# A change to a kernel

A Trainium2 kernel in raw Bass. Each change is traced through the code before it is run; then its result is given, and at the end why.

## The inputs

From the reference program:

~~~python
D_MODEL = 1024
BATCH = 1
SEQ = 256
DEPTH = 2
CHUNK = 64
GDN_HEADS = 4
GDN_DK = 128
GDN_DV = 128
CONV_WIDTH = 4
SWA_HEADS = 8
SWA_KV_HEADS = 2
SWA_DH = 64
SWA_WINDOW = 128
SWA_ROT_DIM = SWA_DH // 4
ROPE_THETA = 500000.0
RET_HEADS = 4
RET_DK = 256
RET_DV = 512
RET_THETA = 10000.0
FFN_DENSE = 2816
N_EXPERTS = 8
TOP_K = 2
FFN_EXPERT = 3584
ALPHA = (2.0 * DEPTH) ** 0.25
BETA = (8.0 * DEPTH) ** -0.25
LN_EPS = 1e-5
NORM_EPS = 1e-6
MASK_VALUE = -1e30
A_QK = GDN_HEADS * GDN_DK
A_V = GDN_HEADS * GDN_DV
B_Q = SWA_HEADS * SWA_DH
B_KV = SWA_KV_HEADS * SWA_DH
EVEN_WIDTHS = (2 * A_QK + A_V, A_V, GDN_HEADS, GDN_HEADS, B_Q, B_KV, B_KV)
EVEN_PROJ = 2 * A_QK + 2 * A_V + 2 * GDN_HEADS + B_Q + 2 * B_KV
D_MIX_EVEN = A_V + B_Q
RET_QK = RET_HEADS * RET_DK
RET_V = RET_HEADS * RET_DV
ODD_WIDTHS = (RET_QK, RET_QK, RET_V, RET_V)
ODD_PROJ = 2 * RET_QK + 2 * RET_V
kernel_name = "hybrid_gdn_swa_retention_moe_block"
~~~

The reference program's inputs, by name, type and shape:

~~~text
x: float32 [1, 256, 1024]
c: float32 [1, 1024]
positions: int32 [1, 256]
cond_w: float32 [2, 1024, 6144]
cond_b: float32 [2, 6144]
ln_w: float32 [2, 2, 1024]
ln_b: float32 [2, 2, 1024]
ev_w_in: float32 [1, 1024, 2824]
ev_conv_w: float32 [1, 4, 1536]
ev_a_log: float32 [1, 4]
ev_dt_bias: float32 [1, 4]
ev_gdn_norm_w: float32 [1, 128]
ev_sinks: float32 [1, 8]
ev_w_out: float32 [1, 1024, 1024]
ffn_w_up: float32 [1, 1024, 5632]
ffn_w_down: float32 [1, 2816, 1024]
od_w_in: float32 [1, 1024, 6144]
od_gn_w: float32 [1, 2048]
od_w_out: float32 [1, 2048, 1024]
moe_w_router: float32 [1, 1024, 8]
moe_b_router: float32 [1, 8]
moe_w_up: float32 [1, 8, 1024, 7168]
moe_w_down: float32 [1, 8, 3584, 1024]
~~~

## The kernel

This version passes the check below. Parts that the changes do not touch are left out, as marked.

~~~python
from contextlib import ExitStack
import numpy as np
import concourse.bass as bass
from concourse import mybir
ALU = mybir.AluOpType
ACT = mybir.ActivationFunctionType
AX = mybir.AxisListType
F32 = mybir.dt.float32
F32R = mybir.dt.float32r
I32 = mybir.dt.int32
P = 128
D = 1024
SEQ = 256
NT = SEQ // P
KC = D // P
CHUNK = 64
GH, GD = 4, 128
# ... lines 18 to 21 left out
SH, SKV, SD = 8, 2, 64
SG = SH // SKV
SROT = SD // 8
RH, RK, RV = 4, 256, 512
FFN = 2816
NE = 8
FFE = 3584
UNIT = 4096
RING = 3
PIECE = UNIT // 2
# ... lines 32 to 77 left out
def psum_plan(plan):
    at, count, turn = {}, [0] * 8, 0
    def use(*key):
        nonlocal turn
        at[key] = (turn % 8, count[turn % 8])
        count[turn % 8] += 1
        turn += 1
    for key in plan:
# ... lines 86 to 132 stand in the diff
    o += [("hT", 1, i) for i in (2, 3, 0, 1)]
# ... lines 134 to 142 stand in the diff
        if h:
            o += [("cond", 1, OD_COND[h - 1])] + [("ret_y", h - 1, t) for t in range(NT)]
# ... lines 145 to 159 left out
def item_plan():
    at, count = {}, [0] * 8
    def use(bank, *key):
        at[key] = (bank, count[bank])
# ... lines 164 to 178 left out
class Steps:
    def __init__(self, eng, sem):
        self.eng, self.sem, self.n, self.base = eng, sem, 0, None
    def do(self, ins):
        ins.then_inc(self.sem, 1)
        self.n += 1
        return self.n
    def wait(self, n=None):
        n = self.n if n is None else n
        self.eng.wait_ge(self.sem, n if self.base is None else self.base + n)
    def then(self, ins):
        self.do(ins)
        self.wait()
# ... lines 192 to 200 left out
def trunk(nc, x, c, positions, cond_w, cond_b, ln_w, ln_b, ev_w_in, ev_conv_w, ev_a_log, ev_dt_bias,
# ... lines 202 to 209 left out
    with ExitStack() as ctx:
        def sb(name, shape, dt=F32):
            return ctx.enter_context(nc.sbuf_tensor(name, shape, dt))
        S = {n: ctx.enter_context(nc.semaphore(n)) for n in SEMS}
# ... lines 214 to 245 left out
        w_hi, eT_hi, w_lo, eT_lo, heT_hi, heT_lo = overlay(
# ... lines 247 to 251 left out
        def carver(region):
            at = [0]
# ... lines 254 to 266 left out
        def per_row(a, n):
            return a.unsqueeze(2).broadcast_to([P, a.shape[-1], n])
# ... lines 269 to 282 left out
        att_v, att_qT, att_kT = up(NT, SKV * SD), up(NT, SG, P), up(NT, P)
        th = lambda a: a.rearrange("p (n j) -> p n j", n=NTH)
        X, Y = th(norm[:, 0:1024]), th(norm[:, 1024:2048])
# ... lines 286 to 292 left out
        om = hs
# ... lines 294 to 297 left out
        scores = conv_flat[:, 0:3072].rearrange("p (b h k) -> p b h k", b=3, h=SH)
# ... lines 299 to 319 left out
        sinks, mx3, sm3, mx, es = low(SH), low(3, SH), low(3, SH), low(NT, SH), low(NT, SH)
# ... lines 321 to 345 left out
        units, landed, last_in, before = {}, [0] * RING, [None] * RING, {}
# ... lines 347 to 353 left out
        part_no, used, split_order = {}, {}, []
# ... lines 355 to 362 left out
        low_mark, n_low = {}, {"w_lo": 0, "w_lo_pool": 0}
        for k in split_order:
            sem = "w_lo_pool" if by_pool(k[:-1], k[-1]) else "w_lo"
            n_low[sem] += 1
            low_mark[k] = (sem, n_low[sem])
# ... lines 368 to 374 left out
        def part_read(eng, key):
            unit = key[:-1]
            if key in used:
                eng.wait_ge(S["piece_used"], used[key])
            elif unit in partial:
                eng.wait_ge(S["down_units"], partial.index(unit) + 1)
# ... lines 381 to 388 left out
        def slot_part(eng, key):
            _, w = weights(eng, *key[:-1])
            return part_view(w[:, key[-1] * PART:(key[-1] + 1) * PART], key)
        def part_buffer(key, low):
            return part_view(w_part[:, part_no[key] % BUFS, low], key)
        def parts_ahead(key):
            last = part_no[(*key, unit_parts(key) - 1)]
            return last + 1 if key == ("ev_in", 3) else min(last + 1 + BUFS, N_PARTS)
        SLOT_USES = N_UNITS // RING
        assert SLOT_USES * RING == N_UNITS
        BLOCKS = ((0, 0), (1, 0), (1, 1))
# ... lines 400 to 403 left out
        def to_fill(pe, *key):
            b, n = fills[key]
            if n:
                pe.wait_ge(bank_free[b], n)
            return banks[b], bank_full[b]
        def filled(eng, *key):
            b, n = fills[key]
            eng.wait_ge(bank_full[b], n + 1)
            return banks[b], bank_free[b]
        def taken(eng, *key):
            b, n = fills[key]
            eng.wait_ge(bank_free[b], n + 1)
# ... lines 416 to 430 left out
        def split(eng, sem, it, n):
            eng.wait_ge(S[sem], it * (2 * N_UNITS) + ({"w_hi": N_PARTS, "w_lo": n_low["w_lo"]}[sem] + n))
# ... lines 433 to 526 left out
        def _(pe):
            mm = nc.tensor.matmul
# ... lines 529 to 536 left out
            def cond(l, u):
                i = cond_n[0]
                cond_n[0] += 1
                bank, full = to_fill(pe, "cond", l, u)
                pe.wait_ge(S["cond_acc"], i + 1)
                mm(bank[:], ones, acc[:, i % 2], start=True, stop=True).then_inc(full, 1)
# ... lines 543 to 546 left out
            def turn(stage, waits, order=(0, 1, 2, 3)):
# ... lines 548 to 557 left out
            def part(*key):
                sem, count = low_mark[key]
# ... lines 560 to 582 left out
            for u in FIRST_COND:
# ... lines 584 to 586 left out
            for t in range(NT):
                for half in range(2):
# ... lines 589 to 595 stand in the diff
                    for i, (bank, full) in enumerate(outs):
                        for k in range(2):
                            kk = 2 * j + k
                            last = three(bank[:, 0:SEQ], [a[:, k, i * P:(i + 1) * P] for a in w],
                                         [a[:, kk] for a in (hT_hi, hT_lo)], kk == 0, kk == KC - 1)
                        if j == 3:
# ... lines 602 to 612 stand in the diff
                bank, full = to_fill(pe, "l2", i)
                mm(bank[:], ones, norm[:, 512 * i:512 * i + 512], start=True, stop=True).then_inc(full, 1)
            pe.wait_ge(S["g_rhs"], 1)
            for t in range(NT):
                bank, full = to_fill(pe, "g_row", t)
                mm(bank[:], ones, g_rhs[:, GH * t:GH * t + GH], start=True, stop=True).then_inc(full, 1)
            pe.wait_ge(S["b_rhs"], 1)
            for t in range(NT):
                bank, full = to_fill(pe, "b_row", t)
                mm(bank[:], ones, b_rhs[:, GH * t:GH * t + GH], start=True, stop=True).then_inc(full, 1)
            bank, full = to_fill(pe, "g_after")
            mm(bank[:, 0:NTH], cpart["after"], g_tok, start=True, stop=True).then_inc(full, 1)
# ... lines 625 to 647 left out
            for t in range(NT):
                bank, full = to_fill(pe, "att_T", t)
                for g in range(SG):
# ... lines 651 to 654 left out
            bank, full = to_fill(pe, "att_T", 2)
            for t in range(NT):
# ... lines 657 to 672 stand in the diff
                for h in range(GH):
# ... lines 674 to 679 stand in the diff
                    if l == 1:
                        taken(pe, "xt", t)
# ... lines 682 to 694 stand in the diff
                products(("u", t), Y, vb)
# ... lines 696 to 701 stand in the diff
                    bank, full = to_fill(pe, "prob_T", b, v)
                    for g in range(SG):
                        last = nc.tensor.transpose(bank[:, g * P:(g + 1) * P], scores[:, b, SG * v + g], ident)
                    last.then_inc(full, 1)
            for t in range(NT):
                mine = [b for b, (tq, _) in enumerate(BLOCKS) if tq == t]
                for b in mine:
                    for v in range(SKV):
                        taken(pe, "prob_T", b, v)
                bank, full = to_fill(pe, "pv", t)
                for h in range(SH):
                    for b in mine:
                        last = mm(bank[:, h * SD:(h + 1) * SD], pT[b][:, h],
# ... lines 715 to 720 stand in the diff
                else:
                    eng.wait_ge(S["v_first"], 1)
            for n in range(4):
                t, rows = n // 2, slice(CHUNK * (n % 2), CHUNK * (n % 2) + CHUNK)
                if n:
                    taken(pe, "w", t)
                    taken(pe, "kv", n - 1)
                    bank, full = to_fill(pe, "ws", n)
                    for h in range(GH):
                        last = mm(bank[:, h * P:(h + 1) * P], wT[:, GH * t + h], state[:, n, h], start=True, stop=True)
# ... lines 731 to 739 left out
            for t in range(NT):
# ... lines 741 to 744 left out
                for h in range(GH):
                    for c_ in range(2):
                        n, rows = 2 * t + c_, slice(CHUNK * c_, CHUNK * c_ + CHUNK)
# ... lines 748 to 753 left out
            turn(1, lambda half, t: taken(pe, "pv", t) if half else pe.wait_ge(S["mix_ready"], t + 1), (2, 3, 0, 1))
# ... lines 755 to 774 left out
            def ffn_turn(u):
                for t in range(NT):
                    taken(pe, "ffn_up", u, t)
                bank, full = to_fill(pe, "ffn_T", u)
# ... lines 779 to 781 left out
                                                   ff_a[:, u % 2, t, j * P:(j + 1) * P], ident)
                last.then_inc(full, 1)
# ... lines 784 to 797 stand in the diff
            def weighted_values(g):
                taken(pe, "ret_s", g)
                for t in range(NT):
                    taken(pe, "od_v", g, t)
                for t in range(NT):
                    bank, full = to_fill(pe, "ret_y", g, t)
                    for j in range(t + 1):
                        b0 = (0, P, 2 * P)[t + j]
                        last = mm(bank[:], r_s[:, b0:b0 + P], r_v[:, g % 2, j], start=(j == 0), stop=(j == t))
# ... lines 807 to 863 left out
            mm(bank[:, 2 * NE:3 * NE], ones, mask[1], start=False, stop=True).then_inc(full, 1)
# ... lines 865 to 875 left out
            def back(it):
                for h in range(2):
                    item_taken(pe, it, "down", h, ago=1)
                for i in range(4):
                    bank, full = item_to_fill(pe, it, "back", i)
                    mm(bank[:], pwT[:, i // 2], ye[:, i % 2], start=True, stop=True).then_inc(full, 1)
# ... lines 882 to 944 left out
        def _(act):
# ... lines 946 to 957 left out
            def cond(l, u):
                if l == 1:
                    if u < 10:
                        act.wait_ge(S["h_ready"], 8)
                    else:
                        act.wait_ge(S["ln_done"], 4)
                bank, free = filled(act, "cond", l, u)
                scale = 1.0 if u // 2 in (1, 4) else 0.0
                f(mod[:, 512 * u:512 * u + 512], bank[:], ACT.Copy, bias=scale).then_inc(free, 1)
# ... lines 967 to 976 left out
            at = [0]
            def split_to(end):
                for key in split_order[at[0]:end]:
                    n = part_no[key]
                    if n >= BUFS:
                        part_read(act, split_order[n - BUFS])
                    f(part_buffer(key, 0), slot_part(act, key), ACT.Copy).then_inc(S["w_hi"], 1)
                at[0] = max(at[0], end)
            def split_ahead(*key):
                split_to(parts_ahead(key))
# ... lines 987 to 992 left out
            for u in FIRST_COND:
                cond(0, u)
            turned(0)
            split_to(BUFS)
# ... lines 997 to 1008 stand in the diff
                f(att_qk[:, t, SH:], bank[:, 0:P].rearrange("p (h d) -> p h d", h=SKV), ACT.Copy).then_inc(S["k_raw"], 1)
                f(att_v[:, t], bank[:, P:2 * P], ACT.Copy).then_inc(free, 1)
            split_ahead("ev_in", 4)
            for t in range(NT):
                copy(("ev_in", 4, t), att_qk[:, t, 0:SH].rearrange("p (g v) d -> p g v d", v=SKV),
                     lambda b: b[:].rearrange("p (v g d) -> p g v d", v=SKV, g=SG))
            act.wait_ge(S["gates_in"], 32)
            act.wait_ge(S["gate_in"], 2)
# ... lines 1017 to 1023 stand in the diff
                copy(("ev_in", 3, t), zs[:, t], func=ACT.Silu)
            for name, lo in (("q_act", 0), ("k_act", GH), ("v_act", 2 * GH)):
                act.wait_ge(S["conv_done"], lo // GH + 1)
                f(conv_y[:, lo:lo + GH], conv_y[:, lo:lo + GH], ACT.Silu).then_inc(S[name], 1)
            for i, name in enumerate(("q_act", "k_act")):
# ... lines 1029 to 1043 left out
            for t in range(NT):
                copy(("xt", t), X[:, GH * t:GH * t + GH], heads)
            for t in range(NT):
                copy(("att_T", t), att_qT[:, t], heads)
            copy(("att_T", 2), att_kT, lambda b: b[:, 0:NT * P].rearrange("p (t j) -> p t j", t=NT))
# ... lines 1049 to 1068 stand in the diff
                act.wait_ge(S["ssq_ready"], t + 1)
                f(rstd_o[:, GH * t:GH * t + GH], ssq[:, GH * t:GH * t + GH], ACT.Sqrt, bias=eps_n,
                  scale=1.0 / GD).then_inc(S["o_rstd"], 1)
# ... lines 1072 to 1076 left out
            split_to(part_no["ev_out", 0, 0] + BUFS)
# ... lines 1078 to 1081 left out
            def ffn_turned(u):
                bank, _ = filled(act, "ffn_T", u)
                f(ffT_hi[:, 2 * u:2 * u + 2], bank[:].rearrange("p (j s) -> p j s", j=2), ACT.Copy) \
                    .then_inc(S["rows_hi"], 1)
            for u in range(FFN // 256):
                split_ahead("ffn_up", u)
                for t in range(NT):
                    if u >= 2:
                        taken(act, "ffn_up", u - 2, t)
# ... lines 1091 to 1102 stand in the diff
            deviations("resid_var", "resid_rstd", NT, eps_ln)
            turned(3)
            def turned_rows(g):
# ... lines 1106 to 1138 left out
            for half in range(2):
                f(w_hi[:, half], w[:, half * PIECE:(half + 1) * PIECE], ACT.Copy).then_inc(S["w_hi"], 1)
# ... lines 1141 to 1147 left out
            def item(it, late=0):
# ... lines 1149 to 1151 left out
                def split_unit(u):
                    w = slot_landed(act, it, u + late)
                    for half in range(2):
                        n = 2 * u + half
                        piece_read(act, it, n - 3)
                        f(w_hi[:, (n + 2 * late) % 3], w[:, half * PIECE:(half + 1) * PIECE], ACT.Copy) \
                            .then_inc(S["w_hi"], 1)
# ... lines 1159 to 1185 left out
        def _(dve):
# ... lines 1187 to 1202 left out
            V.wait()
# ... lines 1204 to 1215 left out
            def cond(l, u):
                i = cond_n[0]
                cond_n[0] += 1
                to = acc[:, i % 2]
                if i >= 2:
                    filled(dve, *cond_order[i - 2])
                _, w = weights(dve, "cond", l, u)
                w = w.rearrange("p (k n) -> p k n", k=KC)
                V.then(ts(to, w[:, 0], cT[:, 0:1], None, ALU.mult))
                for k in range(1, KC):
                    V.then(stt(to, w[:, k], cT[:, k:k + 1], to, ALU.mult, ALU.add))
                for j in range(4):
                    row = 48 * l + 4 * u + j
                    cols = slice(j * P, (j + 1) * P)
                    last = stt(to[0:96, cols], bias_rows[0:96], ident[0:96, row:row + 1], to[0:96, cols], ALU.mult, ALU.add)
                    if j < 3:
                        V.do(last)
                last.then_inc(S["cond_acc"], 1)
            def modulate(l, shift):
                for half in range(2):
# ... lines 1236 to 1241 left out
                    V.wait()
                    for t in range(NT):
                        tt(hs[:, t, cols], hs[:, t, cols], mod[:, a:a + 512], ALU.add).then_inc(S["h_ready"], 1)
            def turned(stage, order=(0, 1, 2, 3)):
                for n, i in enumerate(order):
# ... lines 1247 to 1250 left out
                    tt(hT_lo[to], bank[:].rearrange("p (k s) -> p k s", k=4), hT_hi[to].bitcast(F32),
                       ALU.subtract).then_inc(free, 1)
            at = [0]
            def split_to(end):
                for key in split_order[at[0]:end]:
                    if low_mark[key][0] != "w_lo":
                        continue
                    dve.wait_ge(S["w_hi"], part_no[key] + 1)
                    tt(part_buffer(key, 1), slot_part(dve, key), part_buffer(key, 0).bitcast(F32),
                       ALU.subtract).then_inc(S["w_lo"], 1)
                at[0] = max(at[0], end)
            def split_ahead(*key):
                split_to(parts_ahead(key))
            def rest(it, n, slot, buf):
                split(dve, "w_hi", it, n + 1)
                at = ring[:, slot * UNIT + (n % 2) * PIECE:slot * UNIT + (n % 2 + 1) * PIECE]
                tt(w_lo[:, buf], at, w_hi[:, buf].bitcast(F32), ALU.subtract).then_inc(S["w_lo"], 1)
            rows_n = [0]
            def rows_turned(key, to, view):
# ... lines 1270 to 1273 left out
                tt(lo, view(bank), hi.bitcast(F32), ALU.subtract).then_inc(free, 1)
# ... lines 1275 to 1287 left out
            def layer_norm(stage):
                V.wait()
# ... lines 1290 to 1292 left out
                for t in range(NT):
                    V.wait()
                    nc.vector.bn_aggr(aggr[:, t], stats[:, t]).then_inc(S["resid_var"], 1)
                dve.wait_ge(S["ln_in"], 32 * (stage + 1))
                for t in range(NT):
# ... lines 1298 to 1301 left out
                    tt(xs[:, t], hs[:, t], ln[:, 1], ALU.add).then_inc(S["ln_done"], 1)
                dve.wait_ge(S["ln_done"], NT * stage + NT)
            def narrow_lo(w, n):
                dve.wait_ge(S["nw_hi"], n)
                tt(nw_lo[:], w, nw_hi[:].bitcast(F32), ALU.subtract).then_inc(S["nw_lo"], 1)
            narrow_lo(ab_w, 1)
            for u in FIRST_COND:
                cond(0, u)
            dve.wait_ge(S["x_in"], 16)
            modulate(0, 0)
# ... lines 1312 to 1318 stand in the diff
            as8 = lambda a: a.rearrange("p (t h) -> p t h", t=NT)
            V.then(tt(as8(g_c), ab[:, :, 0:GH], over_all(dtb, NT), ALU.add))
# ... lines 1321 to 1327 stand in the diff
                for u in range(4):
                    taken(dve, "ev_in", i, u)
                for j in range(CONV_W):
                    for ch in range(GH * i, GH * i + GH):
# ... lines 1332 to 1334 left out
                        else:
                            last = stt(conv_y[:, ch], conv_x[:, ch, j:j + SEQ], w, conv_y[:, ch], ALU.mult, ALU.add)
                        if (j, ch) != (CONV_W - 1, GH * i + GH - 1):
                            V.do(last)
# ... lines 1339 to 1345 stand in the diff
            V.do(nc.vector.reciprocal(beta, g_b))
            V.then(ts(g_d, g_a, 2.0, None, ALU.add))
            V.then(nc.vector.reciprocal(g_d, g_d))
# ... lines 1349 to 1351 left out
            for n in range(15, 1, -2):
                V.then(stt(g_d, g_d, 1.0 / n, g_b, ALU.add, ALU.mult))
            V.then(stt(g_d, g_d, 1.0, g_a, ALU.add, ALU.mult))
# ... lines 1355 to 1358 left out
            tt(g_rhs, per_row(g_tok, P), over_all(cpart["upto"], NTH), ALU.mult).then_inc(S["g_rhs"], 1)
            tt(b_rhs, per_row(beta, P), over_all(ident, NTH), ALU.mult).then_inc(S["b_rhs"], 1)
# ... lines 1361 to 1376 left out
            V.wait()
            tt(x1, rope_tmp[0], rope_tmp[1], ALU.subtract).then_inc(S["rope_done"], 1)
            tt(x2, rope_tmp[2], rope_tmp[3], ALU.add).then_inc(S["rope_done"], 1)
# ... lines 1380 to 1400 left out
            for t in range(NT):
                bank, free = filled(dve, "k_tok", t)
                V.do(tt(quad(kbg, t), heads(bank), per_row(quad(bg, t), P), ALU.mult))
                tt(quad(kdec, t), heads(bank), per_row(quad(e_after, t), P), ALU.mult).then_inc(free, 1)
            for t in range(NT):
                bank, free = filled(dve, "v_tok", t)
                tt(quad(vb, t), heads(bank), per_row(quad(beta, t), P), ALU.mult).then_inc(free, 1)
# ... lines 1408 to 1413 left out
            for t in range(NT):
                dve.wait_ge(S["level_mask"], t + 1)
                tt(quad(Y, t), over_all(ident, GH), quad(amasks[0], t), ALU.subtract).then_inc(S["y0_ready"], 1)
            def block_scores(b):
                mask = cpart["att_prev" if b == 1 else "att_own"]
                for v in range(SKV):
                    bank, free = filled(dve, "score", b, v)
                    stt(scores[:, b, SG * v:SG * v + SG], heads(bank), SD ** -0.5, over_all(mask, SG),
                        ALU.mult, ALU.add).then_inc(free, 1)
                    taken(dve, "score", b, v)
                V.then(nc.vector.tensor_reduce(mx3[:, b], scores[:, b], AX.X, ALU.max))
            def subtract_max(b):
# ... lines 1426 to 1431 stand in the diff
                    V.then(tt(mx[:, 1], mx[:, 1], sinks, ALU.max))
# ... lines 1433 to 1440 stand in the diff
                        bank, free = filled(dve, "xax", l, t)
                        taken(dve, *(("xax", l - 1, t) if l > 1 else ("xt", t)))
                        tt(quad(X, t), quad(X, t), heads(bank), ALU.subtract).then_inc(free, 1)
                for t in range(NT):
                    bank, free = filled(dve, "yay", l, t)
                    if l > 1:
                        taken(dve, "yay", l - 1, t)
                    else:
# ... lines 1449 to 1457 stand in the diff
                    bank, free = filled(dve, "ws", n)
                    taken(dve, "u", t)
                    tt(quad(vn[rows], t), quad(U[rows], t), heads(bank)[rows], ALU.subtract).then_inc(free, 1)
                if n < 3:
# ... lines 1462 to 1464 left out
                    else:
                        taken(dve, "kv", n - 1)
                        for h in range(GH):
                            end = rows.stop - 1
                            last = stt(state[:, n + 1, h], state[:, n, h], eG[:, GH * t + h, end:end + 1],
                                       bank[:, h * P:(h + 1) * P], ALU.mult, ALU.add)
                            if h < GH - 1:
                                V.do(last)
                        last.then_inc(free, 1)
            for b in range(3):
                dve.wait_ge(S["prob_exp"], b + 1)
                V.do(nc.vector.tensor_reduce(sm3[:, b], scores[:, b], AX.X, ALU.add))
            dve.wait_ge(S["sink_exp"], 1)
            V.wait()
            V.do(tt(es[:, 0], es[:, 0], sm3[:, 0], ALU.add))
            V.then(tt(es[:, 1], es[:, 1], sm3[:, 1], ALU.add))
            V.then(tt(es[:, 1], es[:, 1], sm3[:, 2], ALU.add))
            V.then(nc.vector.reciprocal(es, es))
            for t in range(NT):
                bank, free = filled(dve, "pv", t)
                tt(om[:, t, GH * GD:].rearrange("p (h d) -> p h d", d=SD), bank[:].rearrange("p (h d) -> p h d", d=SD),
                   per_row(es[:, t], SD), ALU.mult).then_inc(free, 1)
            for t in range(NT):
                taken(dve, "go", t)
                V.then(tt(quad(o_sq, t), quad(o_tok, t), quad(o_tok, t), ALU.mult))
                nc.vector.tensor_reduce(quad(ssq, t), quad(o_sq, t), AX.X, ALU.add).then_inc(S["ssq_ready"], 1)
            for t in range(NT):
                taken(dve, "pv", t)
                dve.wait_ge(S["o_rstd"], t + 1)
                V.then(nc.vector.reciprocal(quad(rstd_o, t), quad(rstd_o, t)))
                V.then(tt(quad(o_tok, t), quad(o_tok, t), per_row(quad(rstd_o, t), P), ALU.mult))
                dve.wait_ge(S["z_w"], t + 1)
                tt(om[:, t, 0:GH * GD].rearrange("p (h d) -> p h d", h=GH), quad(o_tok, t),
# ... lines 1498 to 1507 left out
            def ffn_turned(u):
                rows_turned(("ffn_T", u), [a[:, 2 * u:2 * u + 2] for a in (ffT_hi, ffT_lo)],
                            lambda b: b[:].rearrange("p (j s) -> p j s", j=2))
            for u in range(FFN // 256):
                split_ahead("ffn_up", u)
                for t in range(NT):
                    bank, free = filled(dve, "ffn_up", u, t)
                    dve.wait_ge(S["ffn_silu"], NT * u + t + 1)
                    if u >= 2:
# ... lines 1517 to 1523 stand in the diff
                split_ahead("ffn_down", i)
# ... lines 1525 to 1531 stand in the diff
            layer_norm(1)
            modulate(1, 0)
            turned(3)
            def rotate(h):
                for t in range(NT):
# ... lines 1537 to 1549 left out
                    tt(r_qk[:, t, :, P:2 * P], r_tmp[2], r_tmp[3], ALU.add).then_inc(S["od_rope"], 1)
            def head_norm(g):
# ... lines 1552 to 1555 left out
                for t in range(NT):
# ... lines 1557 to 1561 left out
                    ts(r_y[:, t], bank[:], aggr[:, t, 0:1], rstd[:, t:t + 1], ALU.subtract, ALU.mult).then_inc(free, 1)
# ... lines 1563 to 1600 left out
            tt(logit, bank[:, 0:NT * NE].rearrange("p (t e) -> p t e", t=NT), over_all(rb, NT), ALU.add).then_inc(free, 1)
# ... lines 1602 to 1611 left out
            tt(e12, m2, m1, ALU.subtract).then_inc(S["route_in"], 1)
            mask2 = table[:, 2:4, 0:NE]
            tt(mask2, eq1, eq2, ALU.add).then_inc(S["rank_in"], 1)
# ... lines 1615 to 1645 left out
            def tokens_lo(half, bank_free_, count):
# ... lines 1647 to 1649 left out
                tt(heT_lo[:, to], heads(bank), heT_hi[:, to].bitcast(F32), ALU.subtract).then_inc(free, 1)
# ... lines 1651 to 1654 left out
            V.wait()
# ... lines 1656 to 1666 left out
            V.wait()
# ... lines 1668 to 1673 left out
            def add_back(it):
                for i in range(4):
# ... lines 1676 to 1678 left out
                    tt(to, to, bank[:], ALU.add).then_inc(free, 1)
            def item(it, late=0):
# ... lines 1681 to 1685 left out
                for u in range(N_UNITS):
# ... lines 1687 to 1698 left out
                    if 1 <= u <= N_UP:
# ... lines 1700 to 1702 left out
                        tt(eT_lo[:, to], bank[:, 0:256].rearrange("p (j s) -> p j s", j=2),
                           eT_hi[:, to].bitcast(F32), ALU.subtract).then_inc(free, 1)
# ... lines 1705 to 1719 left out
        def _(pool):
# ... lines 1721 to 1725 left out
            pool.dma_start(gdnw, ev_gdn_norm_w.broadcast_to([P, GD])).then_inc(S["gdnw_in"], 16)
            def load_ln(stage):
# ... lines 1728 to 1733 stand in the diff
                tt(quad(qdT, t), by_tile(0, t), quad(eG, t), ALU.mult).then_inc(S["q_dec"], 1)
            pool.wait_ge(S["gdnw_in"], 16)
            def level(l):
                for t in range(NT):
# ... lines 1738 to 1741 left out
                        pool.wait_ge(S["y0_ready"], t + 1)
                    elif l > 2:
# ... lines 1744 to 1758 stand in the diff
                taken(pool, "ev_in", 3, t)
                z = zs[:, t].rearrange("p (h d) -> p h d", h=GH)
# ... lines 1761 to 1763 left out
            filled(pool, "pv", NT - 1)
            load_ln(0)
            split_to("ev_out", 1)
# ... lines 1767 to 1817 left out
~~~

## The check

Each version is built for the chip and then run in the instruction-level simulator with its race detector on. The run must end, and the outputs must be finite and agree with the reference within bounds. A version can fail by a data race, a semaphore race, a deadlock, NaN or inf, wrong values, a read of memory that it has not written, or a refusal by the build. The simulator fills memory that was never written with NaN and refuses most reads of bytes that still belong to an earlier tile.

## Change 1, to the kernel above

~~~diff
--- before.py
+++ after.py
@@ -86,47 +86,46 @@
         use(*key)
     return at, count
 FIRST_COND = (2, 0, 3, 1)
-UP_COND = {1: 0, 3: 1, 5: 2, 7: 3, 9: 4}
-DOWN_COND = {0: 5, 2: 6, 3: 7}
+UP_COND = {0: (0, 10), 2: (0, 11), 3: (1, 0), 5: (1, 1), 6: (1, 2), 8: (1, 3), 9: (1, 4)}
+DOWN_COND = {0: (1, 5), 2: (1, 6), 3: (1, 7)}
 OD_COND = {0: 8, 1: 9, 2: 10, 3: 11}
 def stream_units():
     c = lambda l, *n: [("cond", l, i) for i in n]
     e = lambda *n: [("ev_in", i) for i in n]
-    order = c(0, *FIRST_COND) + e(0) + c(0, 4) + e(1) + c(0, 5) + e(2, 5, 4) + c(0, 6) + e(3)
-    order += c(0, 7, 8, 9, 10, 11) + [("ev_out", 0), ("ev_out", 1)]
+    order = c(0, *FIRST_COND) + e(0, 1, 2, 5, 4, 3) + c(0, 4, 5, 6, 7, 8, 9)
+    order += [("ev_out", 0), ("ev_out", 1)]
     for i in range(FFN // 256):
-        order += [("ffn_up", i)] + (c(1, UP_COND[i - 1]) if i - 1 in UP_COND else [])
+        order += [("ffn_up", i)] + ([("cond", *UP_COND[i - 1])] if i - 1 in UP_COND else [])
     for i in range(6):
-        order += [("ffn_down", i)] + (c(1, DOWN_COND[i - 1]) if i - 1 in DOWN_COND else [])
+        order += [("ffn_down", i)] + ([("cond", *DOWN_COND[i - 1])] if i - 1 in DOWN_COND else [])
     for h in range(RH):
         order += [("od_qk", h), ("od_v", h), ("od_g", h)] + c(1, OD_COND[h])
     order += [("od_out", i) for i in range(4)]
     return order
 def by_pool(unit, j):
     if unit[0] == "ev_in":
-        return False
+        return j % 2 == 1 or unit[1] == 0
     return j == 3 or unit in (("ev_out", 0), ("ffn_up", 0), ("od_qk", 0))
 def unit_parts(key):
     return 2 if key == ("ffn_down", 5) else 4
 def pe_order():
     o = [("cT",), ("convT",)]
     o += [("cond", 0, u) for u in FIRST_COND] + [("hT", 0, i) for i in range(4)] + [("ab", t) for t in range(NT)]
-    for u, c in ((0, 4), (1, 5), (2, None)):
-        o += [("ev_in", u, i) for i in range(4)] + ([("cond", 0, c)] if c else [])
-    o += [("ev_in", 5, t) for t in range(NT)] + [("ev_in", 4, t) for t in range(NT)] + [("cond", 0, 6)]
-    o += [("ev_in", 3, t) for t in range(NT)]
+    o += [("ev_in", u, i) for u in range(3) for i in range(4)]
+    o += [("ev_in", u, t) for u in (5, 4, 3) for t in range(NT)]
     o += [("l2", i) for i in range(4)]
     o += [("g_row", t) for t in range(NT)] + [("b_row", t) for t in range(NT)] + [("g_after",)]
     o += [("k_tok", t) for t in range(NT)] + [("v_tok", t) for t in range(NT)]
     o += [("kk", t) for t in range(NT)] + [("qk", t) for t in range(NT)]
     o += [("xt", t) for t in range(NT)]
-    o += [("att_T", i) for i in range(3)] + [("score", b, v) for b in range(3) for v in range(SKV)]
+    o += [("att_T", i) for i in range(3)]
     for l in range(1, N_LEVELS):
         o += [("ax", l, t) for t in range(NT)]
+        o += [("cond", 0, 2 + l)] if l > 1 else [("score", b, v) for b in range(3) for v in range(SKV)]
         o += [("xax", l, t) for t in range(NT)] if l < N_LEVELS - 1 else []
-        o += [("yay", l, t) for t in range(NT)] + [("cond", 0, 6 + l)]
-    o += [("u", t) for t in range(NT)] + [("w", t) for t in range(NT)]
-    o += [("prob_T", b, v) for b in range(3) for v in range(SKV)] + [("pv", t) for t in range(NT)]
+        o += [("yay", l, t) for t in range(NT)]
+    o += [("u", t) for t in range(NT)] + [("w", t) for t in range(NT)] + [("cond", 0, 8)]
+    o += [("prob_T", b, v) for b in range(3) for v in range(SKV)] + [("pv", t) for t in range(NT)] + [("cond", 0, 9)]
     for n in range(4):
         o += ([("ws", n)] if n else []) + ([("kv", n)] if n < 3 else [])
     o += [("go", t) for t in range(NT)]
@@ -134,9 +133,10 @@
     o += [("ev_out", u, t) for u in range(2) for t in range(NT)]
     o += [("hT", 2, i) for i in range(4)]
     for u in range(FFN // 256):
-        o += [("ffn_up", u, t) for t in range(NT)] + ([("cond", 1, UP_COND[u - 1])] if u - 1 in UP_COND else [])
+        o += [("ffn_up", u, t) for t in range(NT)] + ([("cond", *UP_COND[u - 1])] if u - 1 in UP_COND else [])
         o += [("ffn_T", u - 1)] if u else []
-    o += [("ffn_down", t, h) for t in range(NT) for h in range(2)] + [("ffn_T", FFN // 256 - 1)] + [("cond", 1, u) for u in DOWN_COND.values()]
+    o += [("ffn_down", t, h) for t in range(NT) for h in range(2)] + [("ffn_T", FFN // 256 - 1)]
+    o += [("cond", *key) for key in DOWN_COND.values()]
     o += [("hT", 3, i) for i in range(4)]
     for h in range(RH):
         o += [("od_qk", h, t) for t in range(NT)]
@@ -589,7 +589,7 @@
                     taken(pe, "hT", 0, 2 * half + t)
                 bank, full = to_fill(pe, "ab", t)
                 narrow(bank[:, 0:8], t).then_inc(full, 1)
-            for u, c_ in ((0, 4), (1, 5), (2, None)):
+            for u in range(3):
                 outs = [to_fill(pe, "ev_in", u, i) for i in range(4)]
                 for j in range(4):
                     w = part("ev_in", u, j)
@@ -602,11 +602,8 @@
                             last.then_inc(full, 1)
                     if j < 3:
                         last.then_inc(S["piece_used"], 1)
-                if c_:
-                    cond(0, c_)
             project(("ev_in", 5), 0, 256)
             project(("ev_in", 4), 0)
-            cond(0, 6)
             project(("ev_in", 3), 0)
             pe.wait_ge(S["squared"], 1)
             for i in range(4):
@@ -657,16 +654,6 @@
                 last = nc.tensor.transpose(
                     bank[:, t * P:(t + 1) * P], att_qk[:, t, SH:SH + SKV].rearrange("p h d -> p (h d)"), ident)
             last.then_inc(full, 1)
-            for i in range(3):
-                taken(pe, "att_T", i)
-            for b, (tq, tk) in enumerate(BLOCKS):
-                for v in range(SKV):
-                    bank, full = to_fill(pe, "score", b, v)
-                    rows = slice(SD * v, SD * v + SD)
-                    for g in range(SG):
-                        last = mm(bank[:, g * P:(g + 1) * P], att_qT[rows, tq, g], att_kT[rows, tk],
-                                  start=True, stop=True)
-                    last.then_inc(full, 1)
             def products(key, lhs, rhs):
                 bank, full = to_fill(pe, *key)
                 t = key[-1]
@@ -674,6 +661,17 @@
                     n = GH * t + h
                     last = mm(bank[:, h * P:(h + 1) * P], lhs[:, n], rhs[:, n], start=True, stop=True)
                 last.then_inc(full, 1)
+            def attention_scores():
+                for i in range(3):
+                    taken(pe, "att_T", i)
+                for b, (tq, tk) in enumerate(BLOCKS):
+                    for v in range(SKV):
+                        bank, full = to_fill(pe, "score", b, v)
+                        rows = slice(SD * v, SD * v + SD)
+                        for g in range(SG):
+                            last = mm(bank[:, g * P:(g + 1) * P], att_qT[rows, tq, g], att_kT[rows, tk],
+                                      start=True, stop=True)
+                        last.then_inc(full, 1)
             for l in range(1, N_LEVELS):
                 for t in range(NT):
                     pe.wait_ge(S["level_mask"], 2 * l + t + 1)
@@ -682,13 +680,16 @@
                     else:
                         taken(pe, "xax", l - 1, t)
                     products(("ax", l, t), amasks[l % 2], X)
+                if l == 1:
+                    attention_scores()
+                else:
+                    cond(0, 2 + l)
                 for name in ("xax", "yay") if l < N_LEVELS - 1 else ("yay",):
                     for t in range(NT):
                         taken(pe, "ax", l, t)
                         if l > 1:
                             taken(pe, "yay", l - 1, t)
                         products((name, l, t), *((Y, AXs) if name == "xax" else (AXs, Y)))
-                cond(0, 6 + l)
             for t in range(NT):
                 taken(pe, "v_tok", t)
                 taken(pe, "yay", N_LEVELS - 1, t)
@@ -696,6 +697,7 @@
             for t in range(NT):
                 taken(pe, "k_tok", t)
                 products(("w", t), kbg, Y)
+            cond(0, 8)
             for b in range(3):
                 pe.wait_ge(S["prob_exp"], b + 1)
                 for v in range(SKV):
@@ -715,6 +717,7 @@
                                   att_v[:, BLOCKS[b][1], (h // SG) * SD:(h // SG + 1) * SD],
                                   start=(b == mine[0]), stop=(b == mine[-1]))
                 last.then_inc(full, 1)
+            cond(0, 9)
             def v_ready(eng, n):
                 if n:
                     taken(eng, "ws", n)
@@ -784,14 +787,14 @@
             for u in range(FFN // 256):
                 project(("ffn_up", u), 2)
                 if u - 1 in UP_COND:
-                    cond(1, UP_COND[u - 1])
+                    cond(*UP_COND[u - 1])
                 if u:
                     ffn_turn(u - 1)
             def ffn_between(i):
                 if i == 1:
                     ffn_turn(FFN // 256 - 1)
                 if i > 1 and i - 2 in DOWN_COND:
-                    cond(1, DOWN_COND[i - 2])
+                    cond(*DOWN_COND[i - 2])
                 taken(pe, "ffn_T", min(2 * i + 1, FFN // 256 - 1))
             down("ffn_down", (ffT_hi, ffT_lo), 6, FFN // P, ffn_between)
             turn(3, h_ready(2))
@@ -997,12 +1000,10 @@
             for t in range(NT):
                 copy(("ab", t), ab[:, t], lambda b: b[:, 0:8])
             act.wait_ge(S["pads_zero"], 1)
-            for u, c_ in ((0, 4), (1, 5), (2, None)):
+            for u in range(3):
                 split_ahead("ev_in", u)
                 for i in range(4):
                     copy(("ev_in", u, i), conv_x[:, 4 * u + i, CONV_W - 1:], lambda b: b[:, 0:SEQ])
-                if c_:
-                    cond(0, c_)
             split_ahead("ev_in", 5)
             for t in range(NT):
                 bank, free = filled(act, "ev_in", 5, t)
@@ -1017,7 +1018,6 @@
             f(g_a, g_a, ACT.Exp, scale=-1.0).then_inc(S["gate_exp"], 1)
             f(g_b, g_b, ACT.Exp).then_inc(S["gate_exp"], 1)
             f(alog, alog, ACT.Exp).then_inc(S["gate_exp"], 1)
-            cond(0, 6)
             act.wait_ge(S["h_ready"], 4)
             split_ahead("ev_in", 3)
             for t in range(NT):
@@ -1049,20 +1049,23 @@
             for l in range(1, N_LEVELS):
                 for t in range(NT):
                     copy(("ax", l, t), AXs[:, GH * t:GH * t + GH], heads)
-                if 2 <= l < 5:
-                    b = l - 2
+                if l > 1:
+                    cond(0, 2 + l)
+                if l > 2:
+                    b = l - 3
                     act.wait_ge(S["score_sub"], b + 1)
                     f(scores[:, b], scores[:, b], ACT.Exp).then_inc(S["prob_exp"], 1)
-                cond(0, 6 + l)
             act.wait_ge(S["sink_sub"], 1)
             f(es, es, ACT.Exp).then_inc(S["sink_exp"], 1)
             for t in range(NT):
                 copy(("u", t), U[:, GH * t:GH * t + GH], heads)
             for t in range(NT):
                 copy(("w", t), wT[:, GH * t:GH * t + GH], heads)
+            cond(0, 8)
             for b in range(3):
                 for v in range(SKV):
                     copy(("prob_T", b, v), pT[b][:, SG * v:SG * v + SG], heads)
+            cond(0, 9)
             for t in range(NT):
                 copy(("go", t), o_tok[:, GH * t:GH * t + GH], heads)
             for t in range(NT):
@@ -1091,12 +1094,12 @@
                     bank, _ = filled(act, "ffn_up", u, t)
                     f(ff_s[:, u % 2, t], bank[:, 0:256], ACT.Silu).then_inc(S["ffn_silu"], 1)
                 if u - 1 in UP_COND:
-                    cond(1, UP_COND[u - 1])
+                    cond(*UP_COND[u - 1])
                 if u:
                     ffn_turned(u - 1)
             for i in range(6):
                 if i > 1 and i - 2 in DOWN_COND:
-                    cond(1, DOWN_COND[i - 2])
+                    cond(*DOWN_COND[i - 2])
                 split_ahead("ffn_down", i)
                 if i == 0:
                     ffn_turned(FFN // 256 - 1)
@@ -1312,7 +1315,6 @@
             turned(0)
             split_to(BUFS)
             split_ahead("ev_in", 0)
-            cond(0, 4)
             for t in range(NT):
                 taken(dve, "ab", t)
             dve.wait_ge(S["gates_in"], 32)
@@ -1321,7 +1323,6 @@
             stt(g_a, g_c, -1.0, g_c, ALU.mult, ALU.max).then_inc(S["gate_in"], 1)
             ts(as8(g_b), ab[:, :, GH:2 * GH], -1.0, 80.0, ALU.mult, ALU.min).then_inc(S["gate_in"], 1)
             split_ahead("ev_in", 1)
-            cond(0, 5)
             taken(dve, "convT")
             for i in range(3):
                 split_ahead(*(("ev_in", 2), ("ev_in", 5), ("ev_in", 4))[i])
@@ -1339,7 +1340,6 @@
                     if j < CONV_W - 1:
                         V.wait()
                 last.then_inc(S["conv_done"], 1)
-            cond(0, 6)
             split_ahead("ev_in", 3)
             dve.wait_ge(S["gate_exp"], 3)
             V.then(ts(g_b, g_b, 1.0, None, ALU.add))
@@ -1426,6 +1426,8 @@
                 tt(scores[:, b], scores[:, b], per_row(mx[:, BLOCKS[b][0]], P), ALU.subtract).then_inc(S["score_sub"], 1)
             def attention(l):
                 if l == 1:
+                    block_scores(2)
+                if l == 2:
                     dve.wait_ge(S["sinks_in"], 16)
                     V.do(tt(mx[:, 0], mx3[:, 0], sinks, ALU.max))
                     V.then(tt(mx[:, 1], mx3[:, 1], mx3[:, 2], ALU.max))
@@ -1433,8 +1435,8 @@
                     tt(es, over_all(sinks, NT), mx, ALU.subtract).then_inc(S["sink_sub"], 1)
                     for b in range(3):
                         subtract_max(b)
-            for b in range(3):
-                block_scores(b)
+            block_scores(0)
+            block_scores(1)
             for l in range(1, N_LEVELS):
                 if l < N_LEVELS - 1:
                     for t in range(NT):
@@ -1449,9 +1451,10 @@
                         dve.wait_ge(S["y0_ready"], t + 1)
                     tt(quad(Y, t), quad(Y, t), heads(bank), ALU.subtract).then_inc(free, 1)
                 attention(l)
-                cond(0, 6 + l)
+                cond(0, 3 + l)
             taken(dve, "u", 0)
             nc.vector.tensor_copy(vn[0:CHUNK, 0:GH], U[0:CHUNK, 0:GH]).then_inc(S["v_first"], 1)
+            cond(0, 9)
             for n in range(4):
                 t, rows = n // 2, slice(CHUNK * (n % 2), CHUNK * (n % 2) + CHUNK)
                 if n:
@@ -1517,7 +1520,7 @@
                         filled(dve, "ffn_T", u - 2)
                     tt(ff_a[:, u % 2, t], ff_s[:, u % 2, t], bank[:, 256:512], ALU.mult).then_inc(free, 1)
                 if u in UP_COND:
-                    cond(1, UP_COND[u])
+                    cond(*UP_COND[u])
                 if u:
                     ffn_turned(u - 1)
             for i in range(6):
@@ -1525,7 +1528,7 @@
                 if i == 0:
                     ffn_turned(FFN // 256 - 1)
                 if i in DOWN_COND:
-                    cond(1, DOWN_COND[i])
+                    cond(*DOWN_COND[i])
             for t in range(NT):
                 for half in range(2):
                     residual(0, 5, ("ffn_down", t, half), t, half)
@@ -1728,6 +1731,16 @@
                 for i, w in enumerate((ln_w, ln_b)):
                     pool.dma_start(ln[:, i], w[stage // 2, stage % 2:stage % 2 + 1, :].broadcast_to([P, D])) \
                         .then_inc(S["ln_in"], 16)
+            at = [0]
+            def split_to(*key):
+                end = parts_ahead(key)
+                for k in split_order[at[0]:end]:
+                    if low_mark[k][0] == "w_lo_pool":
+                        pool.wait_ge(S["w_hi"], part_no[k] + 1)
+                        tt(part_buffer(k, 1), slot_part(pool, k), part_buffer(k, 0).bitcast(F32),
+                           ALU.subtract).then_inc(S["w_lo_pool"], 1)
+                at[0] = end
+            split_to("ev_in", 3)
             pool.wait_ge(S["qk_norm"], 2)
             for t in range(NT):
                 pool.wait_ge(S["exp_row"], t + 1)
@@ -1744,15 +1757,6 @@
                         filled(pool, "ax", l - 2, t)
                     tt(quad(amasks[l % 2], t), quad(aD, t), over_all(cpart["levels"][:, l * P:(l + 1) * P], GH),
                        ALU.mult).then_inc(S["level_mask"], 1)
-            at = [0]
-            def split_to(*key):
-                end = parts_ahead(key)
-                for k in split_order[at[0]:end]:
-                    if low_mark[k][0] == "w_lo_pool":
-                        pool.wait_ge(S["w_hi"], part_no[k] + 1)
-                        tt(part_buffer(k, 1), slot_part(pool, k), part_buffer(k, 0).bitcast(F32),
-                           ALU.subtract).then_inc(S["w_lo_pool"], 1)
-                at[0] = end
             for l in range(4):
                 level(l)
             for t in range(NT):
~~~

### Trace

1. The diff, in its order.
 - `UP_COND`/`DOWN_COND`: values become (layer, unit) pairs. `stream_units` sends the six layer-0 ev_in units first, then conds 4–9. Conds 10 and 11 move into the FFN.
 - `by_pool`: odd ev_in parts and all of ev_in 0 go to Pool (`w_lo_pool`).
 - `pe_order`: scores move after `ax` of level 1, conds 4–7 go into levels 2–5, cond 8 after `w`, cond 9 after `pv`. This reassigns PSUM banks.
 - PE, ACT and DVE bodies: the same moves. `block_scores(2)` goes into `attention(1)`, and the maxima and subtraction into `attention(2)`.
 - FFN bodies: `cond(*...)`.
 - Pool: `split_to` moves up, and `split_to("ev_in", 3)` is called before the `qk_norm` wait.

2. Unit count and cond order. The old stream had conds 7–11 for `cond(0, 6 + l)` over `range(1, N_LEVELS)`, so N_LEVELS is 6 and l runs 1..5. New PE: l=2..5 gives 4,5,6,7, then 8, 9. ACT gives the same. DVE `cond(0, 3 + l)` gives 4..8, then 9. UP_COND adds (0,10),(0,11),(1,0)..(1,4), DOWN_COND (1,5)..(1,7), and OD_COND 8..11. That is still 24 conds. The three engines agree.

3. Can the cond accumulators deadlock? DVE waits `filled(dve, *cond_order[i - 2])`. Cond 6 (DVE, end of l=3) needs PE's cond 4 (l=2). Cond 8 (end of l=5) needs cond 6 (PE at l=4). Cond 9 needs cond 7 (PE at l=5). In reverse, PE cond(0,2+l) needs the DVE cond made at the end of level l−1. Each is earlier, so this closes.

4. Pool splits. Pool waits `w_hi` at `part_no[k] + 1`. ACT raises that only after `part_read` of the part BUFS earlier, so the low half being overwritten has been read. PE's `part` looks up `low_mark[key]`, which names the Pool semaphore and count. Pool now stays in ev_in until ACT has split ev_in 3. ACT's printed route there waits on `gate_in`, `h_ready`, `gates_in` and `pads_zero`. None of those is raised in a printed Pool line after the split; Pool's opening lines 1721–1725 are left out. No cycle is visible.

5. Scores and softmax. DVE reads blocks 0 and 1, then does level 1's xax and yay, then block 2. `mx3[:, 2]` is made by `V.then` before `attention(2)` takes the maxima. ACT exponentiates b = l − 3 for l=3,4,5, so b=0,1,2, each behind `score_sub`. Every value is made before its read.

6. Banks around the scores. With xt0 as turn 0: xt 0–1, att_T 2–4, ax1 5–6, scores 7–12, xax1 13–14, yay1 15–16, ax2 17–18, cond 4 at 19. Turn 19 shares a bank with turn 11, score (2,0). DVE frees that in `attention(1)`, before its own cond 4, and PE needs that cond anyway. xax(2,0) at 20 follows score (2,1) at 12, freed in the same call. These close.

7. FFN conds. With UP_COND key 3, the stream runs up2, up3, c(0,11), up4, c(1,0). The ring slot of c(1,0) is up3's, consumed by the time DVE finishes `ffn_up` 3. Key 0 puts c(0,10) after up1, in ev_out 1's slot. The `mod` columns of (1,0)..(1,4) are overwritten behind `h_ready` 8. Columns 10 and 11 of layer 0 are written by ACT before later `ffn_silu` increments that DVE waits on ahead of `residual(0, 5, ...)`. This closes.

8. Banks around the new cond 9. The plan is pure round robin: `at[key] = (turn % 8, count[turn % 8])`, one turn per key, so a key shares its bank with the key eight places earlier. The new order is `pv` for t=0,1, then `("cond", 0, 9)`, then `([("ws", n)] if n else []) + ([("kv", n)] if n < 3 else [])`. Counted from pv 0:
 - pv 0 = 0, pv 1 = 1, cond 9 = 2
 - kv 0 = 3
 - ws 1 = 4, kv 1 = 5
 - ws 2 = 6, kv 2 = 7
 - ws 3 = 8.
 So ws 3 falls in pv 0's bank, as its next use. Before the change there was no cond here: ws 3 stood at 7, a different bank from pv 0, and the following `go` keys were the first to reuse pv's banks.

9. Who frees pv 0, and when? PE runs `bank, full = to_fill(pe, "ws", n)` at n=3, and `to_fill` waits `bank_free[b]` at the fill's index n, meaning all earlier fills of that bank are freed. For pv 0 the release is DVE's `tt(om[:, t, GH * GD:]..., bank[:]...).then_inc(free, 1)` after `filled(dve, "pv", t)`. That loop follows the whole `for n in range(4)` loop on DVE, then the `sm3` reductions and the reciprocal of `es`.

10. Can DVE reach it without ws 3? In its n loop at n=3 it takes the ws branch: `bank, free = filled(dve, "ws", n)`, waiting for `bank_full` from PE's ws 3. So PE's ws 3 waits for DVE's pv 0 release, and DVE's pv 0 read sits behind its wait for ws 3. Pool touches `pv` only through the wait `filled(pool, "pv", NT - 1)`, and neither ACT nor Pool releases anything there. Does another increment raise that bank's free count? The plan's one release per fill is DVE's, so the count stays one short.

11. Is the cycle certain? Both engines run in program order, the wait values are fixed by the plan, and no schedule changes them. The n=0,1,2 trips complete first: kv 0 to kv 2 use banks 3, 5 and 7 from pv 0, held earlier by prob_T keys that ACT has copied out. The stop comes at n=3.

12. Weighing. The level, score, Pool and FFN moves hold on the printed lines. The added turn of cond 9 makes the distance from pv 0 to ws 3 exactly eight, and DVE's order closes the circle. Nothing found fails earlier. The forecast is a hang with PE at ws 3 and DVE waiting for it.

Verdict before the run: it deadlocks (chance of passing: 3 in 100).

### Result

The version deadlocked.

~~~text
DeadlockException: Deadlock detected!
simulate(): machine quiescent with 30 timeline(s) still parked — deadlock:
  core 0 I-10687: parked on SemWait { wait: SyncWait { sync_type: semaphore, id: 163, ant_name: Some("w_hi"), wait_mode: sem_ge_imm, wait_value: Some(25), wait_reg: None }, receive_overhead_ns: 8 }
  core 0 I-1954: parked on SemWait { wait: SyncWait { sync_type: semaphore, id: 194, ant_name: Some("bank_free5"), wait_mode: sem_ge_imm, wait_value: Some(13), wait_reg: None }, receive_overhead_ns: 29 }
  core 0 I-6426: parked on SemWait { wait: SyncWait { sync_type: semaphore, id: 187, ant_name: Some("bank_full6"), wait_mode: sem_ge_imm, wait_value: Some(14), wait_reg: None }, receive_overhead_ns: 8 }
[cut]
~~~

## Trying a fix

Steps 8 to 10 found it. `bank_free5` at 13 is PE before `ws` 3 (turn 109), lacking DVE's release of `pv` 0 (turn 101). `bank_full6` at 14 fits ACT at `go` 0; `w_hi` at 25 fits Pool at `ev_out`. The message is cut before DVE's wait.

~~~diff
--- before.py
+++ after.py
@@ -126,5 +126,5 @@
         o += [("yay", l, t) for t in range(NT)]
     o += [("u", t) for t in range(NT)] + [("w", t) for t in range(NT)] + [("cond", 0, 8)]
-    o += [("prob_T", b, v) for b in range(3) for v in range(SKV)] + [("pv", t) for t in range(NT)] + [("cond", 0, 9)]
+    o += [("prob_T", b, v) for b in range(3) for v in range(SKV)] + [("cond", 0, 9)] + [("pv", t) for t in range(NT)]
     for n in range(4):
         o += ([("ws", n)] if n else []) + ([("kv", n)] if n < 3 else [])
@@ -706,4 +706,5 @@
                         last = nc.tensor.transpose(bank[:, g * P:(g + 1) * P], scores[:, b, SG * v + g], ident)
                     last.then_inc(full, 1)
+            cond(0, 9)
             for t in range(NT):
                 mine = [b for b, (tq, _) in enumerate(BLOCKS) if tq == t]
@@ -718,5 +719,4 @@
                                   start=(b == mine[0]), stop=(b == mine[-1]))
                 last.then_inc(full, 1)
-            cond(0, 9)
             def v_ready(eng, n):
                 if n:
~~~

`cond` 9 takes turn 101, so `ws` 3 waits only for ACT's copy of it; `pv` moves to 102 and 103, reused by `go` after DVE's n loop. DVE makes `cond(0, 9)` before that loop, and ACT already copies it after `prob_T`, so PE's earlier wait closes. Later turns stay put. The remaining risk is a second fault in the later FFN or left-out lines that the hang hid. Chance of passing: 85 in 100.

The patched version passed the check.

The run confirms that the hang is gone and that no second fault lay behind it in the later FFN lines; the patched version was not run on a chip. The patch cures the fault and keeps every move of the change except the place of `cond` 9. It gives up an overlap: PE's `pv` now waits for DVE's `cond(0, 9)`. DVE's `pv` loop, set before its n loop, is another place to mend.

## Why change 1 failed

The rule comes from the code: a bank's next fill waits for its previous release, so that release must not depend on the next fill, nor on anything that PE does only after it. Before the change `ws` 3 came seven turns after `pv` 0, and `go`, which PE fills after `ws` 3, was the next to use the `pv` banks.

A chip would likely hang too: the Trainium skill's page "Debugging Trainium Hangs" names an unsatisfiable set of semaphore waits as a usual cause; this was not run.

The trace in hindsight. The forecast before the run was right, and steps 8 to 10 decided it.

Step 4 leaned on the left-out Pool lines 1721–1725. The result supports it: a `w_hi` wait one past the 24 `ev_in` parts, likely Pool's, means that those were split. PE having reached `ws` 3 also shows that the waits of steps 3, 5 and 6 close, since the levels, scores and conds up to 9 had run; that their values are right rests on the patched version, which keeps those lines. Step 7, the FFN conds, lay beyond the stop; the patched version keeps those lines and passes.

To carry over. When a key is inserted into, moved within or removed from a round-robin bank plan, recount which later fill now lands eight turns after each earlier one, and check that the release of the earlier fill depends neither on the later fill nor on anything that the filling engine does only after it.
